# A change to a kernel

A Trainium2 kernel in raw Bass. Each change is traced through the code before it is run; then its result is given, and at the end why.

## The inputs

From the reference program:

~~~python
D_MODEL = 1024
BATCH = 1
SEQ = 128
DEPTH = 1
DEC_BATCH = 1
DEC_SEQ = 1024
PAST_LEN = 256
GRID_W = 64
MIX_WIDTH = D_MODEL
POOL_WIDTH = MIX_WIDTH // 4
POOL_WINDOWS = (2, 4, 8, 16)
N_POOL_GROUPS = len(POOL_WINDOWS)
POOL_GROUP = POOL_WIDTH // N_POOL_GROUPS
NA_WIDTH = MIX_WIDTH // 2
NA_HEAD_DIM = 64
NA_HEADS = NA_WIDTH // NA_HEAD_DIM
NA_ROWS = 8
NA_COLS = 16
Q_BLOCK = 128
DN_WIDTH = MIX_WIDTH - POOL_WIDTH - NA_WIDTH
DN_HEAD_DIM = 64
DN_HEADS = DN_WIDTH // DN_HEAD_DIM
DN_CONV = 4
DN_CHUNK = 64
N_EXPERTS = 16
N_EXPERT_GROUPS = 4
EXPERTS_PER_GROUP = N_EXPERTS // N_EXPERT_GROUPS
TOP_K = 2
D_EXPERT = 512
IN_SIZES = (POOL_WIDTH, NA_WIDTH, NA_WIDTH, NA_WIDTH, 3 * DN_WIDTH, DN_WIDTH, 2 * DN_HEADS, 2 * DN_HEADS)
IN_WIDTH = sum(IN_SIZES)
EPS = 1e-6
F32 = jnp.float32
kernel_name = 'hybrid_pool_natten_deltanet_moe_diffusion_step'
~~~

The reference program's inputs, by name, type and shape:

~~~text
x_prompt: float32 [1, 128, 1024]
x_sample: float32 [1, 1024, 1024]
cache_na_k: float32 [1, 1, 8, 256, 64]
cache_na_v: float32 [1, 1, 8, 256, 64]
state_dn: float32 [1, 1, 2, 4, 64, 64]
c: float32 [1, 1024]
c_ctx: float32 [1024]
norm1_g: float32 [1, 1024]
norm2_g: float32 [1, 1024]
w_ada: float32 [1, 1024, 6144]
b_ada: float32 [1, 6144]
w_in: float32 [1, 1024, 2832]
w_out: float32 [1, 1024, 1024]
w_pool: float32 [1, 4, 64, 64]
pool_scale: float32 [1, 256]
q_norm_g: float32 [1, 64]
k_norm_g: float32 [1, 64]
rpb: float32 [1, 8, 15, 31]
dn_conv_w: float32 [1, 4, 768]
dn_a_log: float32 [1, 2, 4]
dn_dt_bias: float32 [1, 2, 4]
dn_norm_g: float32 [1, 64]
w_router: float32 [1024, 16]
b_router: float32 [16]
w_gate: float32 [1, 16, 1024, 512]
w_up: float32 [1, 16, 1024, 512]
w_down: float32 [1, 16, 512, 1024]
~~~

## The kernel

This version passes the check below. Parts that the changes do not touch are left out, as marked.

~~~python
import concourse.bass as bass
# ... lines 2 to 7 stand in the diff
P = 128
D = 1024
KD = D // P
CTX, LAT = 128, 1024
N_TOK = CTX + LAT
NT = N_TOK // P
# ... lines 14 to 17 left out
PAST = 256
N_EXP, GRP, TOP = 16, 4, 2
FF = 512
EPS = 1e-6
NEG = -1e30
GRID = 64
RPB_W = 31
RPB_REP = 66
RPB_ROW = RPB_REP * RPB_W
POOL_PAD = 8
POOL_CTX = POOL_PAD
POOL_LAT = POOL_CTX + CTX + POOL_PAD
POOL_ROW = POOL_LAT + LAT + POOL_PAD
CONV_CTX = 1
# ... lines 32 to 37 stand in the diff
COL_Q = COL_POOL + POOL_W
COL_K = COL_Q + NA_W
COL_V = COL_K + NA_W
COL_DN = COL_V + NA_W
COL_Z = COL_DN + 3 * DN_W
CST = {}
_at = 0
for _name, _n in (("ident", P), ("tri_f", P), ("tri_b", P), ("block", P), ("strict_f", P), ("strict_b", P),
                  ("level_f", 6 * P), ("level_b", 6 * P), ("colmask", GRID), ("before", P), ("ones", P),
                  ("grid16", 16), ("token", NT), ("over_id", OVER)):
    CST[_name] = (_at, _n)
    _at += _n
CST_W = _at
# ... lines 51 to 56 stand in the diff
        n = 1
        for x in shape:
            n *= x
        assert at + n <= s.WORDS, (at, n)
        v = arena[:, at:at + n]
        if len(shape) == 2:
            v = v.rearrange("p (a b) -> p a b", a=shape[0])
# ... lines 64 to 69 stand in the diff
    s.ident, s.tri_f, s.tri_b, s.block = cst("ident"), cst("tri_f"), cst("tri_b"), cst("block")
    s.strict_f, s.strict_b = cst("strict_f"), cst("strict_b")
    s.level_f, s.level_b = cst("level_f", 6, P), cst("level_b", 6, P)
    s.colmask, s.before, s.ones = cst("colmask"), cst("before"), cst("ones")
    s.grid16, s.token, s.over_id = cst("grid16"), cst("token"), cst("over_id")
    at = CST_W
    s.mod_a1 = view(at, KD, 2); at += 16
    s.mod_b1 = view(at, KD, 2); at += 16
    s.gain1 = view(at, KD); at += 8
    s.gain2 = view(at, KD); at += 8
# ... lines 80 to 88 left out
    s.silu = view(B, KD, 2)
    s.cond = view(B + 16, KD, 2)
    s.mod = view(B + 32, 6 * D)
    s.ada_ring = [view(B + 32 + 6 * D + i * 4096, KD, 512) for i in range(4)]
    s.b_ada = view(B + 32 + 6 * D + 4 * 4096, 6 * D)
    s.hT = view(B, KD, N_TOK)
# ... lines 95 to 100 left out
    s.w_ring = [view(37876 + 4096 * i, KD * 512) for i in range(2)]
# ... lines 102 to 123 left out
    at = 28516
# ... lines 125 to 138 left out
    at = 37876
# ... lines 140 to 153 left out
    s.w_out = view(21604, KD, D)
# ... lines 155 to 157 left out
    s.h2T = view(27648, KD, N_TOK)
# ... lines 159 to 161 left out
    s.w_router = view(41984, KD, N_EXP)
# ... lines 163 to 165 left out
    at = 52000
# ... lines 167 to 172 left out
    at = 27648
# ... lines 174 to 181 left out
        s.route[name] = view(at, N_EXP); at += N_EXP
    s.over_cmp = view(at, OVER, N_EXP)
    s.we_ring = [view(3072 + 4096 * i, 4096) for i in range(6)]
    s.hg = [view(27648 + 2048 * i, 2, D) for i in range(2)]
    s.hgT = [view(31744 + 2048 * i, KD, CAP) for i in range(2)]
# ... lines 187 to 192 stand in the diff
    s.y_hi = [view(14336 + D * i, D) for i in range(2)]
    s.y_lo = [view(16384 + D * i, D) for i in range(2)]
    s.big_a = view(37876, NT * DN_W)
    s.big_b = view(37876 + NT * DN_W, NT * DN_W)
def stage_modulation(nc, s, d):
    sem = s.sem
    loaded, exp_done = sem("small_loaded"), sem("cond_exp_done")
    ada_in = [sem(f"ada_in{i}") for i in range(4)]
    silu_done, rows_done, copied = sem("silu_done"), sem("mod_rows_done"), sem("mod_rows_copied")
    stored, turned, chain = sem("mod_rows_stored"), sem("mod_turned"), sem("mod_chain")
    w_ada = d["w_ada"][0].rearrange("(k p) n -> p k n", p=P)
    NB = 6 * D // 512
    with nc.Block() as block:
        @block.sync
        def _(sp):
            sp.dma_start(s.cst, d["consts"]).then_inc(loaded, 16)
            with nc.allow_non_contiguous_dma(reason="small vectors onto partitions"):
# ... lines 210 to 212 left out
                for h in range(2):
                    rows = slice(h * HEAD, (h + 1) * HEAD)
                    sp.dma_start(s.qgain[rows, :], d["q_norm_g"].rearrange("a b -> b a")).then_inc(loaded, 16)
                    sp.dma_start(s.kgain[rows, :], d["k_norm_g"].rearrange("a b -> b a")).then_inc(loaded, 16)
# ... lines 217 to 229 left out
        def _(act):
            act.wait_ge(loaded, 16 * 11)
            nc.scalar.activation(s.silu, s.cond, ACT.Silu).then_inc(silu_done, 1)
        @block.vector
        def _(dve):
            nc.vector.memset(s.epsc, EPS)
            for n in range(NB):
# ... lines 237 to 239 left out
                cols = slice(n * 512, (n + 1) * 512)
                nc.vector.tensor_tensor(s.mod[0:2, cols], s.bank[n % 2][0:2, :], s.b_ada[0:2, cols],
# ... lines 242 to 244 left out
            tr = s.bank[2][:, 0:32].rearrange("p (v k c) -> p v k c", v=2, k=KD)
            nc.vector.tensor_copy(s.mod_b1, tr[:, 0])
            for c in range(2):
                nc.vector.scalar_tensor_tensor(s.mod_a1[:, :, c], tr[:, 1, :, c], 1.0, s.gain1, ALU.add, ALU.mult)
        @block.tensor
        def _(pe):
            pe.wait_ge(silu_done, 1)
            for n in range(NB):
# ... lines 253 to 255 left out
                for k in range(KD):
                    mm = nc.tensor.matmul(s.bank[n % 2][0:2, :], s.silu[:, k, :], s.ada_ring[n % 4][:, k, :],
                                          start=(k == 0), stop=(k == KD - 1))
                mm.then_inc(rows_done, 1)
            pe.wait_ge(copied, NB)
            for v in range(2):
                for k in range(KD):
                    at = (v * KD + k) * 2
                    tr = nc.tensor.transpose(s.bank[2][:, at:at + 2], s.mod[0:2, v * D + k * P:v * D + (k + 1) * P],
                                             s.ident[0:2, 0:2])
            tr.then_inc(turned, 1)
def stage_norm1(nc, s, d):
    sem = s.sem
    x_in = [sem(f"x_in{i}") for i in range(NT)]
    squared, std_done, rstd_done = sem("n1_squared"), sem("n1_std_done"), sem("n1_rstd_done")
    xn_ready, turned, act_out, dve_out = sem("xn_ready"), sem("xn_turned"), sem("n1_act_out"), sem("n1_dve_out")
    def place(t):
        return [s.bank[2 * (t % 2)], s.bank[2 * (t % 2) + 1]]
    with nc.Block() as block:
        @block.sync
        def _(sp):
            for t in range(NT):
                src = d["x_prompt"][0] if t == 0 else d["x_sample"][0, (t - 1) * P:t * P, :]
                sp.dma_start(s.x_all[:, t, :], src).then_inc(x_in[t], 16)
        @block.scalar
        def _(act):
# ... lines 282 to 286 left out
            for t in range(NT):
                act.wait_ge(turned, t + 1)
                c = 0 if t == 0 else 1
                for k in range(KD // 2):
                    ps = place(t)[k // 4][:, (k % 4) * P:(k % 4 + 1) * P]
                    nc.scalar.activation(s.hT[:, k, t * P:(t + 1) * P], ps, ACT.Identity, bias=s.mod_b1[:, k, c:c + 1],
                                         scale=s.mod_a1[:, k, c:c + 1]).then_inc(act_out, 1)
        @block.vector
        def _(dve):
# ... lines 296 to 305 left out
            for t in range(NT):
# ... lines 307 to 310 left out
                for k in range(KD // 2, KD):
                    ps = place(t)[k // 4][:, (k % 4) * P:(k % 4 + 1) * P]
                    nc.vector.tensor_scalar(s.hT[:, k, t * P:(t + 1) * P], ps, s.mod_a1[:, k, c:c + 1],
                                            s.mod_b1[:, k, c:c + 1], ALU.mult, ALU.add).then_inc(dve_out, 1)
        @block.tensor
        def _(pe):
            for t in range(NT):
                pe.wait_ge(xn_ready, t + 1)
                if t >= 2:
                    pe.wait_ge(act_out, 4 * (t - 1))
                    pe.wait_ge(dve_out, 4 * (t - 1))
                for k in range(KD):
                    tr = nc.tensor.transpose(place(t)[k // 4][:, (k % 4) * P:(k % 4 + 1) * P],
                                             s.xn_ring[t % 3][:, k * P:(k + 1) * P], s.ident)
                tr.then_inc(turned, 1)
def stage_project(nc, s, d):
    sem = s.sem
# ... lines 328 to 331 left out
    product, act_out, dve_out, padded, v_stored = sem("proj_product"), sem("proj_act_out"), sem("proj_dve_out"), sem("proj_padded"), s.out_sem["v_stored"]
# ... lines 333 to 335 left out
    for g, (col, width, kind) in enumerate(groups):
# ... lines 337 to 357 left out
    with nc.Block() as block:
        @block.sync
        def _(sp):
# ... lines 361 to 365 left out
            sp.wait_ge(act_out, last_v // 2 + 1)
            sp.wait_ge(dve_out, last_v // 2 + 1)
# ... lines 368 to 371 left out
        def _(pool):
# ... lines 373 to 378 left out
            for i in range(OVER):
                pool.dma_start(d["slot_rows"][(N_EXP * CAP) + i * P:(N_EXP * CAP) + (i + 1) * P, :], s.zero_rows).then_inc(rows_zeroed, 16)
            pool.wait_ge(rows_zeroed, 16 * OVER)
        @block.scalar
        def _(act):
            for i in range(0, len(units), 2):
                act.wait_ge(product, i + 1)
                nc.scalar.copy(units[i][3], out_of(i)).then_inc(act_out, 1)
        @block.vector
        def _(dve):
            for i in range(1, len(units), 2):
                dve.wait_ge(product, i + 1)
                nc.vector.tensor_copy(units[i][3], out_of(i)).then_inc(dve_out, 1)
        @block.tensor
        def _(pe):
            for i, (g, wc, (t0, n), _) in enumerate(units):
                if i == 0 or units[i - 1][0] != g:
                    pe.wait_ge(w_loaded[g % 2], 16 * (g // 2 + 1))
                if i >= 4:
                    pe.wait_ge(act_out if i % 2 == 0 else dve_out, (i - 4) // 2 + 1)
# ... lines 399 to 406 left out
                mm.then_inc(product, 1)
def stage_heads(nc, s, d):
    sem = s.sem
    cache_in, gain_in = sem("cache_in"), sem("kgain_row_in")
    squared, summed, std_done, r_done = sem("qk_squared"), sem("qk_summed"), sem("qk_std_done"), sem("qk_r_done")
    scaled, turned, out = sem("qk_scaled"), sem("qk_turned"), sem("qk_out")
# ... lines 413 to 415 left out
    with nc.Block() as block:
        @block.sync
        def _(sp):
            for i in range(2):
                rows = slice(i * P, (i + 1) * P)
                sp.dma_start(s.kc_tm[:, i, :].rearrange("p (h d) -> p h d", h=NA_H),
                             d["cache_na_k"][0, 0, :, rows, :].rearrange("h p d -> p h d")).then_inc(cache_in, 16)
# ... lines 423 to 479 left out
    rows, kh = LAT // GRID, 8
    for i in range(rows // 2):
        first = [min(max(r - kh // 2, 0), rows - kh) for r in (2 * i, 2 * i + 1)]
# ... lines 483 to 487 left out
    sem = s.sem
    bias_in, bias_ready = [sem(f"bias_in{i}") for i in range(2)], sem("bias_ready")
    scored, biased, neg_max, weighted = sem("at_scored"), sem("at_biased"), sem("at_neg_max"), sem("at_weighted")
    turned, act_out, dve_out = sem("at_turned"), sem("at_act_out"), sem("at_dve_out")
# ... lines 492 to 657 left out
    sem = s.sem
    small_in, chain, conv_done, silu_done = sem("dn_small_in"), sem("dn_chain"), sem("conv_done"), sem("conv_silu_done")
    turned, act_out, dve_out = sem("dn_turned"), sem("dn_act_out"), sem("dn_dve_out")
# ... lines 661 to 763 left out
def stage_dn_scan(nc, s, d):
    sem = s.sem
    both = lambda name: [sem(f"{name}_{x}") for x in "fb"]
    state_in, state_out, start = sem("state_in"), s.out_sem["state_out"], sem("dn_start")
    kb_ready, kv_ready, turned, cast, kbt = both("kb_ready"), both("kv_ready"), both("sc_turned"), both("qk_cast"), both("kbt")
# ... lines 769 to 778 left out
    W = 4 * P
# ... lines 780 to 787 left out
    with nc.Block() as block:
# ... lines 789 to 836 left out
        def _(dve):
# ... lines 838 to 845 left out
            for n in range(NT):
# ... lines 847 to 887 left out
                for j in range(2):
                    for r in dirs:
                        c = chunk_order(r)[j]
                        rows, b = slice(c * HEAD, (c + 1) * HEAD), s.bank[4 * r:4 * r + 4]
                        S = (s.S_ctx if n == 0 else s.S_lat)[0:HEAD, r]
# ... lines 893 to 896 left out
                    for r in dirs:
# ... lines 898 to 900 left out
                        S = (s.S_ctx if n == 0 else s.S_lat)[0:HEAD, r]
# ... lines 902 to 910 left out
        def _(pe):
            for n in range(NT):
                for r in dirs:
# ... lines 914 to 925 left out
                    tr.then_inc(turned[r], 1)
# ... lines 927 to 929 left out
                    mm.then_inc(spread[r], 1)
                for r in dirs:
# ... lines 932 to 934 left out
                    for h in range(4):
# ... lines 936 to 938 left out
                        mm = nc.tensor.matmul(b[2][:, cols], s.skT[r][0:HEAD, cols], s.sqT[r][0:HEAD, cols], start=True, stop=True)
                    mm.then_inc(gram[r], 1)
                for m in range(1, 6):
                    for r in dirs:
                        b = s.bank[4 * r:4 * r + 4]
                        pe.wait_ge(inv_ready[r], 6 * n + m)
                        for h in range(4):
                            cols = slice(h * P, (h + 1) * P)
                            mm = nc.tensor.matmul(b[0][:, cols], s.LT[r][:, cols], s.X[r][:, cols], start=True, stop=True)
                        mm.then_inc(y_done[r], 1)
                    for r in dirs:
                        b = s.bank[4 * r:4 * r + 4]
                        pe.wait_ge(y_ready[r], 5 * n + m)
                        for h in range(4):
                            cols = slice(h * P, (h + 1) * P)
                            if m < 5:
                                nc.tensor.matmul(b[1][:, cols], s.Z[r][:, cols], s.Y[r][:, cols], start=True, stop=True)
                            mm = nc.tensor.matmul(b[2][:, cols], s.Y[r][:, cols], s.Z[r][:, cols], start=True, stop=True)
                        mm.then_inc(dxz[r], 1)
                for r in dirs:
# ... lines 959 to 961 left out
                    for h in range(4):
                        cols, hd = slice(h * P, (h + 1) * P), slice(h * HEAD, (h + 1) * HEAD)
                        nc.tensor.matmul(b[0][0:HEAD, cols], s.kg[r][:, hd], s.Z[r][:, cols], start=True, stop=True)
                        mm = nc.tensor.matmul(b[1][:, hd], s.Z[r][:, cols], s.vb[r][:, hd], start=True, stop=True)
                    mm.then_inc(wu_done[r], 1)
                for j in range(2):
                    for r in dirs:
                        c = chunk_order(r)[j]
                        rows, b = slice(c * HEAD, (c + 1) * HEAD), s.bank[4 * r:4 * r + 4]
                        S = (s.S_ctx if n == 0 else s.S_lat)[0:HEAD, r]
# ... lines 972 to 976 left out
                        for h in range(4):
                            hd = slice(h * HEAD, (h + 1) * HEAD)
                            mm = nc.tensor.matmul(b[0][rows, hd], heads(s.swT[r])[0:HEAD, h, rows], S[:, h, :], start=True, stop=True)
                        mm.then_inc(ws_done[r], 1)
                    for r in dirs:
                        c = chunk_order(r)[j]
                        rows, b = slice(c * HEAD, (c + 1) * HEAD), s.bank[4 * r:4 * r + 4]
                        S = (s.S_ctx if n == 0 else s.S_lat)[0:HEAD, r]
# ... lines 985 to 989 left out
                        for h in range(4):
# ... lines 991 to 993 left out
                            mm = nc.tensor.matmul(b[3][0:HEAD, hd], s.kd[r][rows, hd], s.vn[r][rows, hd], start=True, stop=True)
                        mm.then_inc(step_done[r], 1)
def stage_dn_finish(nc, s, d):
    sem = s.sem
# ... lines 998 to 1000 left out
    with nc.Block() as block:
# ... lines 1002 to 1005 left out
        def _(act):
            nc.scalar.activation(s.big_a, s.o_dn.rearrange("p t c -> p (t c)"), ACT.Square).then_inc(squared, 1)
            nc.scalar.activation(s.big_b.rearrange("p (t c) -> p t c", t=NT), s.zba[:, :, 0:DN_W], ACT.Silu).then_inc(z_done, 1)
# ... lines 1009 to 1025 left out
def stage_pool(nc, s, d):
    sem = s.sem
# ... lines 1028 to 1033 left out
    with nc.Block() as block:
# ... lines 1035 to 1060 left out
        def _(pe):
            pe.wait_ge(pooled, 1)
            pe.wait_ge(wp_in, 64)
            for i, (c, (at, _, n)) in enumerate(units):
                for half in range(2):
                    rows = slice(half * HEAD, (half + 1) * HEAD)
                    mm = nc.tensor.matmul(s.bank[i][rows, 0:n], s.w_pool[rows, c, :], s.pooled[rows, c, at:at + n], start=True, stop=True)
                mm.then_inc(mapped, 1)
# ... lines 1069 to 1073 left out
def stage_turn_mix(nc, s, d):
    sem = s.sem
    turned, out = sem("mix_turned"), sem("mix_out")
    with nc.Block() as block:
        @block.tensor
        def _(pe):
            for t in range(NT):
                if t >= 4:
                    pe.wait_ge(out, t - 3)
                for c in range(2):
                    tr = nc.tensor.transpose(s.bank[t % 4][:, c * P:(c + 1) * P], s.o_dn[:, t, c * P:(c + 1) * P], s.ident)
                tr.then_inc(turned, 1)
# ... lines 1086 to 1091 left out
def stage_output(nc, s, d):
    sem = s.sem
    w_in, g_in, x_in = sem("w_out_in"), sem("g1_in"), [sem(f"xr_in{i}") for i in range(2)]
    product, gated, added = sem("out_product"), sem("out_gated"), sem("out_added")
    mix = [s.o_poolT[:, c] for c in range(2)] + [s.o_naT[:, c] for c in range(4)] + [s.o_dnT[:, c] for c in range(2)]
    with nc.Block() as block:
        @block.sync
        def _(sp):
            wv = d["w_out"][0].rearrange("(k p) n -> p k n", p=P)
            for half in range(2):
                sp.dma_start(s.w_out[:, :, half * 512:(half + 1) * 512], wv[:, :, half * 512:(half + 1) * 512]).then_inc(w_in, 16)
            for c in range(2):
                sp.dma_start(s.g1_row[:, c, :], d["mod_rows"][c:c + 1, 2 * D:3 * D].to_broadcast([P, D])).then_inc(g_in, 16)
            for t in range(NT):
                if t >= 2:
                    sp.wait_ge(added, t - 1)
                src = d["x_prompt"][0] if t == 0 else d["x_sample"][0, (t - 1) * P:t * P, :]
                sp.dma_start(s.xr_ring[t % 2], src).then_inc(x_in[t % 2], 16)
        @block.tensor
        def _(pe):
            pe.wait_ge(w_in, 32)
            for t in range(NT):
                if t >= 4:
                    pe.wait_ge(gated, t - 3)
                for half in range(2):
                    for k in range(KD):
                        mm = nc.tensor.matmul(s.bank[2 * (t % 4) + half], mix[k][:, t * P:(t + 1) * P],
                                              s.w_out[:, k, half * 512:(half + 1) * 512], start=(k == 0), stop=(k == KD - 1))
                mm.then_inc(product, 1)
# ... lines 1121 to 1129 left out
def stage_norm2(nc, s, d):
    sem = s.sem
    rows_in, squared, std_done, rstd_done, chain = [sem("n2_" + n) for n in ("in", "sq", "std", "rstd", "chain")]
    a_done, h_half, h_ready, h_stored = sem("n2_a"), sem("n2_half"), sem("h2_ready"), [sem(f"h2_stored{i}") for i in range(3)]
    turned, act_out, dve_out, zeroed = sem("h2_turned"), sem("h2_act_out"), sem("h2_dve_out"), sem("slots_zeroed")
    zero_set = sem("zero_set")
    logits_done = sem("logits_done")
    with nc.Block() as block:
        @block.sync
        def _(sp):
            for c in range(2):
                sp.dma_start(s.b2_row[:, c, :], d["mod_rows"][c:c + 1, 3 * D:4 * D].to_broadcast([P, D])).then_inc(rows_in, 16)
# ... lines 1142 to 1147 stand in the diff
                sp.wait_ge(h_ready, t + 1)
                sp.dma_start(d["h2_rows"][t * P:(t + 1) * P, :], s.h2_ring[t % 3]).then_inc(h_stored[t % 3], 16)
            for i in range(3):
                sp.wait_ge(h_stored[i], 16 * NT // 3)
            sp.wait_ge(zeroed, 16)
        @block.scalar
        def _(act):
# ... lines 1155 to 1158 left out
            for t in range(NT):
                act.wait_ge(turned, t + 1)
                nc.scalar.copy(s.h2T[:, 0:4, t * P:(t + 1) * P], s.bank[2 * (t % 2)].rearrange("p (a b) -> p a b", a=4)).then_inc(act_out, 1)
        @block.vector
        def _(dve):
# ... lines 1164 to 1181 left out
            for t in range(NT):
# ... lines 1183 to 1185 left out
                nc.vector.tensor_copy(s.h2T[:, 4:8, t * P:(t + 1) * P],
                                      s.bank[2 * (t % 2) + 1].rearrange("p (a b) -> p a b", a=4)).then_inc(dve_out, 1)
        @block.tensor
        def _(pe):
            for t in range(NT):
                pe.wait_ge(h_ready, t + 1)
                if t >= 2:
                    pe.wait_ge(act_out, t - 1)
                    pe.wait_ge(dve_out, t - 1)
                for k in range(KD):
                    tr = nc.tensor.transpose(s.bank[2 * (t % 2) + k // 4][:, (k % 4) * P:(k % 4 + 1) * P],
                                             s.h2_ring[t % 3][:, k * P:(k + 1) * P], s.ident)
                tr.then_inc(turned, 1)
            pe.wait_ge(act_out, NT)
            pe.wait_ge(dve_out, NT)
            pe.wait_ge(rows_in, 96)
            for t in range(NT):
                for k in range(KD):
                    mm = nc.tensor.matmul(s.bank[4][:, t * N_EXP:(t + 1) * N_EXP], s.h2T[:, k, t * P:(t + 1) * P],
                                          s.w_router[:, k, :], start=(k == 0), stop=(k == KD - 1))
            mm.then_inc(logits_done, 1)
def stage_route(nc, s, d):
    sem = s.sem
# ... lines 1209 to 1211 left out
    with nc.Block() as block:
# ... lines 1213 to 1236 left out
        def _(dve):
# ... lines 1238 to 1266 left out
            nc.vector.nop().then_inc(mask_ready, 1)
# ... lines 1268 to 1280 left out
            for k in range((N_TOK - CAP + P - 1) // P):
                link(nc.vector.tensor_scalar(R["o16"], R["total"], CAP + k * P + 0.5, None, ALU.is_gt))
                tt(R["over"], R["over"], R["o16"], ALU.add)
            link(nc.vector.tensor_tensor_scan(R["cum"], s.ones[:, 0:N_EXP], R["over"], 0.0, ALU.mult, ALU.add))
            tt(R["o16"], R["cum"], R["over"], ALU.subtract)
            link(nc.vector.tensor_scalar(R["o16"], R["o16"], float(P), float((N_EXP - 1) * CAP), ALU.mult, ALU.add))
            tt(R["o16"], R["o16"], s.grid16, ALU.subtract)
            link(nc.vector.tensor_scalar(R["tmp"], R["slot"], CAP - 0.5, None, ALU.is_gt))
# ... lines 1289 to 1294 left out
            tt(R["lo"], R["lo"], R["hi"], ALU.subtract)
# ... lines 1296 to 1298 left out
            nc.vector.nop().then_inc(slots_ready, 1)
# ... lines 1300 to 1302 left out
            tt(R["rank"], R["weight"], R["rank"], ALU.subtract)
            link(nc.vector.tensor_reduce(s.w_lo, t16(R["rank"]), AX.X, ALU.add))
            ex = R["rank"][:, 0:OVER].rearrange("p (a b) -> p a b", b=1)
            wide = s.over_cmp
            link(nc.vector.tensor_tensor(wide, R["cum"].unsqueeze(1).to_broadcast([P, OVER, N_EXP]),
                                         s.over_id.unsqueeze(2).to_broadcast([P, OVER, N_EXP]), ALU.is_le))
            link(nc.vector.tensor_reduce(R["tmp"][:, 0:OVER], wide, AX.X, ALU.add))
# ... lines 1310 to 1443 stand in the diff
    FB = FF // P
    Wv = [s.we_ring[j].rearrange("p (k n) -> p k n", n=(FF, FF, D)[j]) for j in range(3)]
    kinds = ("w_gate", "w_up", "w_down")
    sem = s.sem
    idx_in, w_in, rows_in, turned, out = sem("fu_idx"), sem("fu_w"), sem("fu_rows"), sem("fu_turned"), sem("fu_out")
    gate_up, silu_done, hid_ready, down, y_ready, stored = [sem("fu_" + n) for n in ("gate_up", "silu", "hid", "down", "y", "stored")]
    counted = [idx_in, w_in, turned, out, gate_up, silu_done, hid_ready, down, y_ready, stored]
    with nc.If(n_over > 0):
        with nc.Fori(0, OVER) as o:
            with nc.Block() as block:
                @block.sync
                def _(sp):
                    with nc.allow_non_contiguous_dma(reason="one token number per slot"):
                        sp.dma_start(s.further_idx, d["slot_token"][bass.ds(first + o * P, P), :]).then_inc(idx_in, 16)
                    e = sp.value_load(s.over_table[0:1, bass.ds(o, 1)], min_val=0, max_val=N_EXP - 1)
                    for j, kind in enumerate(kinds):
                        src = d[kind][0].rearrange("e (k p) n -> p (e k) n", p=P)
                        k = src.shape[1] // N_EXP
                        sp.dma_start(Wv[j], src[:, bass.ds(e * k, k), :]).then_inc(w_in, 16)
                    sp.wait_ge(y_ready, 4)
                    sp.dma_start(d["slot_rows"][bass.ds(first + o * P, P), :], s.y_ring[0]).then_inc(stored, 16)
                    sp.wait_ge(stored, 16)
                @block.gpsimd
                def _(pool):
                    pool.wait_ge(idx_in, 16)
                    nc.gpsimd.indirect_dma_start(out=s.hg[0][:, 0, :], out_offset=None, in_=d["h2_rows"],
# ... lines 1470 to 1472 left out
                def _(pe):
                    pe.wait_ge(rows_in, o * 16 + 16)
                    for k in range(KD):
                        tr = nc.tensor.transpose(s.bank[k // 4][:, (k % 4) * P:(k % 4 + 1) * P], s.hg[0][:, 0, k * P:(k + 1) * P], s.ident)
                    tr.then_inc(turned, 1)
                    pe.wait_ge(out, 2)
                    pe.wait_ge(w_in, 48)
                    for f in range(FB):
                        for j in range(2):
                            for k in range(KD):
                                mm = nc.tensor.matmul(s.bank[2 + f][:, j * P:(j + 1) * P], Wv[j][:, k, f * P:(f + 1) * P],
                                                      s.hgT[0][:, k, 0:P], start=(k == 0), stop=(k == KD - 1))
                        mm.then_inc(gate_up, 1)
                    pe.wait_ge(hid_ready, FB)
                    for half in range(2):
                        for f in range(FB):
                            mm = nc.tensor.matmul(s.bank[6 + half], s.hid[0][:, f, 0:P], Wv[2][:, f, half * 512:(half + 1) * 512],
                                                  start=(f == 0), stop=(f == FB - 1))
                    mm.then_inc(down, 1)
                @block.scalar
                def _(act):
                    act.wait_ge(turned, 1)
                    for half in range(2):
                        nc.scalar.copy(s.hgT[0][:, 4 * half:4 * half + 4, 0:P], s.bank[half].rearrange("p (a b) -> p a b", a=4)).then_inc(out, 1)
                    for f in range(FB):
                        act.wait_ge(gate_up, f + 1)
                        nc.scalar.activation(s.further_gate[:, f, :], s.bank[2 + f][:, 0:P], ACT.Silu).then_inc(silu_done, 1)
                @block.vector
                def _(dve):
                    for f in range(FB):
                        dve.wait_ge(silu_done, f + 1)
                        nc.vector.tensor_tensor(s.hid[0][:, f, 0:P], s.further_gate[:, f, :], s.bank[2 + f][:, P:2 * P], ALU.mult).then_inc(hid_ready, 1)
                    dve.wait_ge(down, 1)
                    for half in range(2):
                        nc.vector.tensor_copy(s.y_ring[0][:, half * 512:(half + 1) * 512], s.bank[6 + half]).then_inc(y_ready, 2)
# ... lines 1508 to 1511 left out
def stage_combine(nc, s, d):
    sem = s.sem
    g_in, in_hi, in_lo = sem("g2_in"), [sem(f"y_hi{i}") for i in range(2)], [sem(f"y_lo{i}") for i in range(2)]
    chain, ready, stored = sem("cb_chain"), sem("y_ready"), s.out_sem["y_out"]
    with nc.Block() as block:
        @block.sync
        def _(sp):
            for c in range(2):
                sp.dma_start(s.g2_row[:, c, :], d["mod_rows"][c:c + 1, 5 * D:6 * D].to_broadcast([P, D])).then_inc(g_in, 16)
            for t in range(NT):
                sp.wait_ge(ready, t + 1)
                dst = d["out_y_prompt"][0] if t == 0 else d["out_y_sample"][0, (t - 1) * P:t * P, :]
                sp.dma_start(dst, s.x1[:, t, :]).then_inc(stored, 16)
# ... lines 1525 to 1578 left out
def pool_counts():
    import numpy as np
    out = np.ones((P, 2, POOL_ROW), np.float32)
    for g, win in enumerate((2, 4, 8, 16)):
        for at, n in ((POOL_CTX, CTX), (POOL_LAT, LAT)):
# ... lines 1584 to 1590 left out
IN_SHAPES = {
    "x_prompt": (1, CTX, D), "x_sample": (1, LAT, D), "cache_na_k": (1, 1, NA_H, PAST, HEAD),
    "cache_na_v": (1, 1, NA_H, PAST, HEAD), "state_dn": (1, 1, 2, DN_H, HEAD, HEAD), "c": (1, D), "c_ctx": (D,),
    "norm1_g": (1, D), "norm2_g": (1, D), "w_ada": (1, D, 6 * D), "b_ada": (1, 6 * D), "w_in": (1, D, IN_W),
    "w_out": (1, D, D), "w_pool": (1, 4, HEAD, HEAD), "pool_scale": (1, POOL_W), "q_norm_g": (1, HEAD),
    "k_norm_g": (1, HEAD), "dn_conv_w": (1, 4, 3 * DN_W), "dn_a_log": (1, 2, DN_H), "dn_dt_bias": (1, 2, DN_H),
    "dn_norm_g": (1, HEAD), "w_router": (D, N_EXP), "b_router": (N_EXP,), "w_gate": (1, N_EXP, D, FF),
    "w_up": (1, N_EXP, D, FF), "w_down": (1, N_EXP, FF, D),
}
def declare(nc, inputs):
# ... lines 1601 to 1606 left out
    for name, a in own.items():
        a = np.ascontiguousarray(a)
        arrays[f"in_{name}"] = a
        d[name] = nc.dram_tensor(f"in_{name}", a.shape, F32, kind="ExternalInput").ap()
    outs = [("out_y_prompt", (1, CTX, D)), ("out_y_sample", (1, LAT, D)), ("out_k", (1, 1, NA_H, CTX, HEAD)),
            ("out_v", (1, 1, NA_H, CTX, HEAD)), ("out_state", (1, 1, 2, DN_H, HEAD, HEAD))]
    for name, shape in outs:
        d[name] = nc.dram_tensor(name, shape, F32, kind="ExternalOutput").ap()
    d["rpb_rows"] = nc.dram_tensor("rpb_rows", (NA_H * 15, RPB_ROW), F32).ap()
    d["mod_rows"] = nc.dram_tensor("mod_rows", (2, 6 * D), F32).ap()
    d["h2_rows"] = nc.dram_tensor("h2_rows", (N_TOK, D), F32).ap()
    d["slot_token"] = nc.dram_tensor("slot_token", (SLOTS, 1), U32).ap()
# ... lines 1619 to 1624 stand in the diff
    s.bank = [psum[:, 512 * i:512 * (i + 1)] for i in range(8)]
    s.pair = [psum[:, 1024 * i:1024 * (i + 1)] for i in range(4)]
    return arrays, d, [n for n, _ in outs], s
def run_stage(nc, s, d, stage):
    held = []
    def sem(name):
        held.append(nc.alloc_semaphore(name))
        return held[-1]
    s.sem = sem
# ... lines 1634 to 1645 left out
~~~

## The check

Each version is built for the chip and then run in the instruction-level simulator with its race detector on. The run must end, and the outputs must be finite and agree with the reference within bounds. A version can fail by a data race, a semaphore race, a deadlock, NaN or inf, wrong values, a read of memory that it has not written, or a refusal by the build. The simulator fills memory that was never written with NaN and refuses most reads of bytes that still belong to an earlier tile.

## Change 1, to the kernel above

~~~diff
--- before.py
+++ after.py
@@ -2,6 +2,7 @@
 from concourse import mybir
 F32 = mybir.dt.float32
 U32 = mybir.dt.uint32
+F32R = mybir.dt.float32r
 ALU = mybir.AluOpType
 ACT = mybir.ActivationFunctionType
 AX = mybir.AxisListType
@@ -32,6 +33,8 @@
 CONV_LAT = CONV_CTX + CTX + 2 + 1
 CONV_ROW = CONV_LAT + LAT + 2
 CAP = 256
+UNITS = 6
+UNIT_X, UNIT_H = 7, 6
 OVER = (2 * N_TOK - 2 * CAP) // P
 SLOTS = N_EXP * CAP + OVER * P
 COL_POOL = 0
@@ -51,6 +54,7 @@
 class Store:
     pass
 def views(nc, s):
+    base = (nc.sbuf_base + 31) // 32 * 32
     arena = nc.alloc_sbuf_tensor("arena", [P, s.WORDS], F32)
     s.arena = arena
     def view(at, *shape):
@@ -64,6 +68,12 @@
         elif len(shape) == 3:
             v = v.rearrange("p (a b c) -> p a b c", a=shape[0], b=shape[1])
         return v
+    def parts(name, at, *shape):
+        n = 1
+        for x in shape:
+            n *= x
+        v = nc.alloc_sbuf_tensor_at(name, [P, n], F32R, offset=base + 4 * at)[:, :]
+        return v.rearrange("p (a b) -> p a b", a=shape[0]) if len(shape) == 2 else v
     s.view = view
     s.cst = view(0, CST_W)
     cst = lambda name, *shape: view(CST[name][0], *(shape or (CST[name][1],)))
@@ -187,6 +197,16 @@
     s.hid = [view(35840 + 1024 * i, 4, CAP) for i in range(2)]
     s.sg = [view(37888 + 256 * i, CAP) for i in range(2)]
     s.y_ring = [view(38400 + 1024 * i, D) for i in range(3)]
+    s.unit_x = [view(3072 + 2048 * i, 2048) for i in range(UNIT_X)]
+    s.unit_low = [parts(f"unit_low{i}", 3072 + 2048 * i, 2048) for i in range(UNIT_X)]
+    s.unit_high = [parts(f"unit_high{i}", 17408 + 2048 * i, 2048) for i in range(UNIT_H)]
+    s.hg_rows = view(29696, 2, D)
+    s.hgT_high = parts("hgT_high", 31744, KD, CAP)
+    s.hgT_low = parts("hgT_low", 33792, KD, CAP)
+    s.hid_high = parts("hid_high", 35840, 4, CAP)
+    s.hid_low = parts("hid_low", 36864, 4, CAP)
+    s.hid_whole = [view(38400 + 256 * i, CAP) for i in range(2)]
+    s.y_rows = [view(38912 + 1024 * i, D) for i in range(3)]
     s.further_gate = view(41472, 4, P)
     s.further_idx = view(41984, 1).bitcast(U32)
     s.g2_row = view(12288, 2, D)
@@ -1142,6 +1162,8 @@
                 sp.dma_start(s.a2_row[:, c, :], d["mod_rows"][c:c + 1, 4 * D:5 * D].to_broadcast([P, D])).then_inc(rows_in, 16)
             sp.dma_start(s.n2_row, d["norm2_g"].to_broadcast([P, D])).then_inc(rows_in, 16)
             sp.dma_start(s.w_router, d["w_router"].rearrange("(k p) e -> p k e", p=P)).then_inc(rows_in, 16)
+            for j in range(UNIT_X):
+                load_unit(sp, s, d, j)
             sp.wait_ge(zero_set, 1)
             sp.dma_start(d["slot_token"].rearrange("(p a) b -> p (a b)", p=P), s.zero_slots).then_inc(zeroed, 16)
             for t in range(NT):
@@ -1310,134 +1332,204 @@
             link(nc.vector.tensor_scalar(R["tmp"][:, 0:OVER], R["tmp"][:, 0:OVER], float(N_EXP - 1), None, ALU.min))
             nc.vector.tensor_copy(s.over_table[:, 0:OVER], R["tmp"][:, 0:OVER])
             nc.vector.tensor_copy(s.over_table[:, OVER:OVER + 1], R["cum"][:, N_EXP - 1:N_EXP])
+def unit_source(d, j):
+    e, half = j // UNITS, (j % UNITS) // 2 % 2
+    kind = ("w_gate", "w_up", "w_gate", "w_up", "w_down", "w_down")[j % UNITS]
+    if kind == "w_down":
+        half = j % 2
+    src = d[kind][0, e].rearrange("(k p) n -> p k n", p=P)
+    k = src.shape[1] // 2
+    return src[:, half * k:(half + 1) * k, :]
+def load_unit(sp, s, d, j):
+    src = unit_source(d, j)
+    sp.dma_start(s.unit_x[j % UNIT_X].rearrange("p (k n) -> p k n", n=src.shape[2]), src).then_inc(s.unit_in[j % UNIT_X], 16)
 def stage_experts(nc, s, d):
     sem = s.sem
-    w_in = [sem(f"we_in{i}") for i in range(6)]
-    gathered, turned, act_out, dve_out = [sem(f"gathered{i}") for i in range(2)], sem("hg_turned"), sem("hg_act_out"), sem("hg_dve_out")
-    gate_up, silu_done, hid_ready, down_done = sem("gate_up"), sem("hid_silu"), sem("hid_ready"), sem("down_done")
+    high_done, low_done, first_half = sem("unit_high"), sem("unit_low"), sem("first_half")
+    gathered, turned, rows_high, rows_low = sem("gathered"), sem("hg_turned"), sem("rows_high"), sem("rows_low")
+    gate_up, silu_done, hid_done = sem("gate_up"), sem("hid_silu"), sem("hid_done")
+    hid_high, hid_low, down_done = sem("hid_high"), sem("hid_low"), sem("down_done")
     y_act, y_dve, y_stored = sem("y_act"), sem("y_dve"), [sem(f"y_stored{i}") for i in range(3)]
-    kinds = ("w_gate", "w_up", "w_down")
-    FB = FF // P
-    def place(e, j):
-        return (3 * e + j) % 6
+    FB, KH = FF // P, KD // 2
+    N_UNITS = UNITS * N_EXP
+    def high(j, n):
+        return s.unit_high[j % UNIT_H].rearrange("p (k n) -> p k n", n=n)
+    def low(j, n):
+        return s.unit_low[j % UNIT_X].rearrange("p (k n) -> p k n", n=n)
+    def multiplied(eng, j):
+        e, k = j // UNITS, j % UNITS
+        if k < 2:
+            eng.wait_ge(first_half, e + 1)
+        elif k < 4:
+            eng.wait_ge(gate_up, FB * (e + 1))
+        else:
+            eng.wait_ge(down_done, 2 * (e + 1))
     with nc.Block() as block:
         @block.sync
         def _(sp):
-            for e in range(N_EXP):
-                for j, kind in enumerate(kinds):
-                    if e >= 2:
-                        if kind == "w_down":
-                            sp.wait_ge(down_done, 2 * (e - 1))
-                        else:
-                            sp.wait_ge(gate_up, FB * (e - 1))
-                    src = d[kind][0, e].rearrange("(k p) n -> p k n", p=P)
-                    dst = s.we_ring[place(e, j)].rearrange("p (k n) -> p k n", n=src.shape[2])
-                    sp.dma_start(dst, src).then_inc(w_in[place(e, j)], 16)
+            for j in range(UNIT_X, N_UNITS):
+                multiplied(sp, j - UNIT_X)
+                load_unit(sp, s, d, j)
         @block.gpsimd
         def _(pool):
             for e in range(N_EXP):
-                if e >= 2:
-                    pool.wait_ge(turned, 2 * (e - 1))
+                if e >= 1:
+                    pool.wait_ge(turned, 2 * e)
                 for i in range(2):
-                    nc.gpsimd.indirect_dma_start(out=s.hg[e % 2][:, i, :], out_offset=None, in_=d["h2_rows"],
+                    nc.gpsimd.indirect_dma_start(out=s.hg_rows[:, i, :], out_offset=None, in_=d["h2_rows"],
                                                  in_offset=bass.IndirectOffsetOnAxis(ap=s.slot_idx[:, 2 * e + i:2 * e + i + 1], axis=0)
-                                                 ).then_inc(gathered[e % 2], 16)
+                                                 ).then_inc(gathered, 16)
         @block.scalar
         def _(act):
+            def split(j):
+                if j >= N_UNITS:
+                    return
+                act.wait_ge(s.unit_in[j % UNIT_X], 16 * (j // UNIT_X + 1))
+                if j >= UNIT_H:
+                    multiplied(act, j - UNIT_H)
+                nc.scalar.copy(s.unit_high[j % UNIT_H], s.unit_x[j % UNIT_X]).then_inc(high_done, 1)
             def turned_out(e):
                 for i in range(2):
                     act.wait_ge(turned, 2 * e + i + 1)
-                    if e >= 2:
-                        act.wait_ge(gate_up, FB * (e - 1))
-                    nc.scalar.copy(s.hgT[e % 2][:, 0:4, i * P:(i + 1) * P], s.bank[0].rearrange("p (a b) -> p a b", a=4)).then_inc(act_out, 1)
+                    for b in range(2):
+                        nc.scalar.copy(s.hgT_high[:, 4 * b:4 * b + 4, i * P:(i + 1) * P],
+                                       s.bank[2 * i + b].rearrange("p (a b) -> p a b", a=4)).then_inc(rows_high, 1)
+            def hid_split(u):
+                act.wait_ge(hid_done, u + 1)
+                nc.scalar.copy(s.hid_high[:, u % FB, :], s.hid_whole[u % 2]).then_inc(hid_high, 1)
+            split(0)
+            split(1)
             turned_out(0)
             for e in range(N_EXP):
+                for j in range(2, UNITS):
+                    split(UNITS * e + j)
                 for f in range(FB):
                     u = FB * e + f
                     act.wait_ge(gate_up, u + 1)
                     if u >= 2:
-                        act.wait_ge(hid_ready, u - 1)
-                    nc.scalar.activation(s.sg[u % 2], s.bank[2 + u % 2][:, 0:CAP], ACT.Silu).then_inc(silu_done, 1)
+                        act.wait_ge(hid_done, u - 1)
+                    nc.scalar.activation(s.sg[u % 2], s.bank[4 + f][:, 0:CAP], ACT.Silu).then_inc(silu_done, 1)
+                    if f >= 1:
+                        hid_split(u - 1)
+                hid_split(FB * e + FB - 1)
                 if e + 1 < N_EXP:
                     turned_out(e + 1)
+                split(UNITS * (e + 1))
+                split(UNITS * (e + 1) + 1)
                 for i in range(2):
                     v = 2 * e + i
                     act.wait_ge(down_done, v + 1)
                     if v >= 3:
                         act.wait_ge(y_stored[v % 3], 16 * (v // 3))
-                    nc.scalar.copy(s.y_ring[v % 3][:, 0:512], s.bank[4 + 2 * i]).then_inc(y_act, 1)
+                    nc.scalar.copy(s.y_rows[v % 3][:, 0:512], s.bank[2 * i]).then_inc(y_act, 1)
                     act.wait_ge(y_act, v + 1)
                     act.wait_ge(y_dve, v + 1)
-                    act.dma_start(d["slot_rows"][v * P:(v + 1) * P, :], s.y_ring[v % 3]).then_inc(y_stored[v % 3], 16)
+                    act.dma_start(d["slot_rows"][v * P:(v + 1) * P, :], s.y_rows[v % 3]).then_inc(y_stored[v % 3], 16)
             for i in range(3):
                 act.wait_ge(y_stored[i], 16 * len(range(i, 2 * N_EXP, 3)))
         @block.vector
         def _(dve):
+            def split(j):
+                if j >= N_UNITS:
+                    return
+                dve.wait_ge(high_done, j + 1)
+                nc.vector.tensor_tensor(s.unit_low[j % UNIT_X], s.unit_x[j % UNIT_X], s.unit_high[j % UNIT_H].bitcast(F32), ALU.subtract).then_inc(low_done, 1)
             def turned_out(e):
                 for i in range(2):
-                    dve.wait_ge(turned, 2 * e + i + 1)
-                    if e >= 2:
-                        dve.wait_ge(gate_up, FB * (e - 1))
-                    nc.vector.tensor_copy(s.hgT[e % 2][:, 4:8, i * P:(i + 1) * P], s.bank[1].rearrange("p (a b) -> p a b", a=4)).then_inc(dve_out, 1)
+                    for b in range(2):
+                        dve.wait_ge(rows_high, 4 * e + 2 * i + b + 1)
+                        cols = slice(i * P, (i + 1) * P)
+                        nc.vector.tensor_tensor(s.hgT_low[:, 4 * b:4 * b + 4, cols], s.bank[2 * i + b].rearrange("p (a b) -> p a b", a=4),
+                                                s.hgT_high[:, 4 * b:4 * b + 4, cols].bitcast(F32), ALU.subtract).then_inc(rows_low, 1)
+            def hid_split(u):
+                dve.wait_ge(hid_high, u + 1)
+                nc.vector.tensor_tensor(s.hid_low[:, u % FB, :], s.hid_whole[u % 2], s.hid_high[:, u % FB, :].bitcast(F32),
+                                        ALU.subtract).then_inc(hid_low, 1)
+            split(0)
+            split(1)
             turned_out(0)
             for e in range(N_EXP):
+                for j in range(2, UNITS):
+                    split(UNITS * e + j)
                 for f in range(FB):
                     u = FB * e + f
                     dve.wait_ge(silu_done, u + 1)
-                    if e >= 2 and f == 0:
-                        dve.wait_ge(down_done, 2 * (e - 1))
-                    nc.vector.tensor_tensor(s.hid[e % 2][:, f, :], s.sg[u % 2], s.bank[2 + u % 2][:, CAP:2 * CAP], ALU.mult).then_inc(hid_ready, 1)
+                    if u >= 2:
+                        dve.wait_ge(hid_low, u - 1)
+                    nc.vector.tensor_tensor(s.hid_whole[u % 2], s.sg[u % 2], s.bank[4 + f][:, CAP:2 * CAP], ALU.mult).then_inc(hid_done, 1)
+                    if f >= 1:
+                        hid_split(u - 1)
+                hid_split(FB * e + FB - 1)
                 if e + 1 < N_EXP:
                     turned_out(e + 1)
+                split(UNITS * (e + 1))
+                split(UNITS * (e + 1) + 1)
                 for i in range(2):
                     v = 2 * e + i
                     dve.wait_ge(down_done, v + 1)
                     if v >= 3:
                         dve.wait_ge(y_stored[v % 3], 16 * (v // 3))
-                    nc.vector.tensor_copy(s.y_ring[v % 3][:, 512:1024], s.bank[5 + 2 * i]).then_inc(y_dve, 1)
+                    nc.vector.tensor_copy(s.y_rows[v % 3][:, 512:1024], s.bank[2 * i + 1]).then_inc(y_dve, 1)
         @block.tensor
         def _(pe):
+            def three(out, w, x, first, last):
+                nc.tensor.matmul(out, w[0], x[0], start=first, stop=False)
+                nc.tensor.matmul(out, w[0], x[1], start=False, stop=False)
+                return nc.tensor.matmul(out, w[1], x[0], start=False, stop=last)
             def turn(e):
+                pe.wait_ge(gathered, 32 * (e + 1))
                 for i in range(2):
-                    v = 2 * e + i
-                    if i == 0:
-                        pe.wait_ge(gathered[e % 2], 32 * (e // 2 + 1))
-                    if v >= 1:
-                        pe.wait_ge(act_out, v)
-                        pe.wait_ge(dve_out, v)
+                    if e >= 2:
+                        pe.wait_ge(y_act, 2 * (e - 2) + i + 1)
+                        pe.wait_ge(y_dve, 2 * (e - 2) + i + 1)
                     for k in range(KD):
-                        tr = nc.tensor.transpose(s.bank[k // 4][:, (k % 4) * P:(k % 4 + 1) * P], s.hg[e % 2][:, i, k * P:(k + 1) * P], s.ident)
+                        tr = nc.tensor.transpose(s.bank[2 * i + k // 4][:, (k % 4) * P:(k % 4 + 1) * P],
+                                                 s.hg_rows[:, i, k * P:(k + 1) * P], s.ident)
                     tr.then_inc(turned, 1)
+            def gate_up_half(e, h):
+                j = UNITS * e + 2 * h
+                pe.wait_ge(low_done, j + 2)
+                order = [(k, f) for k in range(KH) for f in range(FB)] if h == 0 else [(k, f) for f in range(FB) for k in range(KH)]
+                for k, f in order:
+                    for w in range(2):
+                        cols = slice(f * P, (f + 1) * P)
+                        kk = h * KH + k
+                        mm = three(s.bank[4 + f][:, w * CAP:(w + 1) * CAP], (high(j + w, FF)[:, k, cols], low(j + w, FF)[:, k, cols]),
+                                   (s.hgT_high[:, kk, :], s.hgT_low[:, kk, :]), (kk, w) == (0, 0), (kk, w) == (KD - 1, 1))
+                    if h == 1 and k == KH - 1:
+                        mm.then_inc(gate_up, 1)
+                if h == 0:
+                    mm.then_inc(first_half, 1)
+            def down(e):
+                j = UNITS * e + 4
+                pe.wait_ge(low_done, j + 2)
+                for i in range(2):
+                    rows = slice(i * P, (i + 1) * P)
+                    if e + 1 < N_EXP:
+                        pe.wait_ge(rows_low, 4 * (e + 1) + 2 * (i + 1))
+                    elif e >= 1:
+                        pe.wait_ge(y_act, 2 * (e - 1) + i + 1)
+                        pe.wait_ge(y_dve, 2 * (e - 1) + i + 1)
+                    for f in range(FB):
+                        if i == 0:
+                            pe.wait_ge(hid_high, FB * e + f + 1)
+                            pe.wait_ge(hid_low, FB * e + f + 1)
+                        for half in range(2):
+                            cols = slice(half * 512, (half + 1) * 512)
+                            mm = three(s.bank[2 * i + half], (s.hid_high[:, f, rows], s.hid_low[:, f, rows]),
+                                       (high(j + f // 2, D)[:, f % 2, cols], low(j + f // 2, D)[:, f % 2, cols]), f == 0, f == FB - 1)
+                    mm.then_inc(down_done, 1)
             turn(0)
             for e in range(N_EXP):
-                pe.wait_ge(act_out, 2 * e + 2)
-                pe.wait_ge(dve_out, 2 * e + 2)
-                W = [s.we_ring[place(e, j)].rearrange("p (k n) -> p k n", n=(FF, FF, D)[j]) for j in range(3)]
-                for j in range(2):
-                    pe.wait_ge(w_in[place(e, j)], 16 * (e // 2 + 1))
-                for f in range(FB):
-                    u = FB * e + f
-                    if u >= 2:
-                        pe.wait_ge(hid_ready, u - 1)
-                    for j in range(2):
-                        for k in range(KD):
-                            mm = nc.tensor.matmul(s.bank[2 + u % 2][:, j * CAP:(j + 1) * CAP], W[j][:, k, f * P:(f + 1) * P],
-                                                  s.hgT[e % 2][:, k, :], start=(k == 0), stop=(k == KD - 1))
-                    mm.then_inc(gate_up, 1)
+                pe.wait_ge(rows_high, 4 * (e + 1))
+                pe.wait_ge(rows_low, 4 * (e + 1))
+                if e >= 1:
+                    pe.wait_ge(hid_done, FB * e)
+                gate_up_half(e, 0)
+                gate_up_half(e, 1)
                 if e + 1 < N_EXP:
                     turn(e + 1)
-                pe.wait_ge(w_in[place(e, 2)], 16 * (e // 2 + 1))
-                pe.wait_ge(hid_ready, FB * (e + 1))
-                for i in range(2):
-                    v = 2 * e + i
-                    if e >= 1:
-                        pe.wait_ge(y_act, v - 1)
-                        pe.wait_ge(y_dve, v - 1)
-                    for half in range(2):
-                        for f in range(FB):
-                            mm = nc.tensor.matmul(s.bank[4 + 2 * i + half], s.hid[e % 2][:, f, i * P:(i + 1) * P],
-                                                  W[2][:, f, half * 512:(half + 1) * 512], start=(f == 0), stop=(f == FB - 1))
-                    mm.then_inc(down_done, 1)
+                down(e)
 def stage_further(nc, s, d):
     n_over = nc.values_load(s.over_table[0:1, OVER:OVER + 1], min_val=0, max_val=OVER)
     first = N_EXP * CAP
@@ -1619,6 +1711,7 @@
     d["slot_rows"] = nc.dram_tensor("slot_rows", (SLOTS, D), F32).ap()
     s = Store()
     s.out_sem = {name: nc.alloc_semaphore(name) for name in ("v_stored", "kn_stored", "state_out", "y_out")}
+    s.unit_in = [nc.alloc_semaphore(f"unit_in{i}") for i in range(UNIT_X)]
     s.WORDS = 53120
     views(nc, s)
     psum = nc.alloc_psum_tensor("psum", [P, 8 * 512], F32)
~~~

### Trace

1. Hunks in order.
   - F32R, UNITS=6, UNIT_X=7 and UNIT_H=6 are added.
   - `base` and `parts` place F32R tensors over the arena's bytes.
   - New views are `unit_x`/`unit_low` at 3072, `unit_high` at 17408, `hg_rows`, `hgT_high/low`, `hid_high/low`, `hid_whole` and `y_rows`.
   - `stage_norm2` issues seven weight loads early.
   - `stage_experts` is rewritten with split operands, three matmuls per product and PSUM banks 0-3 and 4-7.
   - `unit_in`, seven persistent semaphores, is allocated in the setup.

2. Layout in words.
   - `unit_x` is 3072 + 7·2048 = 17408, and `unit_high` ends at 17408 + 6·2048 = 29696.
   - `hg_rows` ends at 31744, `hgT_high` at 33792 and `hgT_low` at 35840.
   - `hid_high` ends at 36864, `hid_low` at 37888 and `sg` at 38400.
   - `hid_whole` ends at 38912, and `y_rows` at 38912 + 3072 = 41984.
   - Nothing inside the stage overlaps except `unit_low` on `unit_x`, by design. `y_rows[2]` covers `further_gate` (41472), which is written only in the later stage. The `alloc_sbuf_tensor_at` tensors lie within the arena and add no space.

3. Does the early load hit live data in norm2? It writes 3072..17408. Printed norm2 views are `h2T` at 27648..36864 and `w_router` at 41984. The mix operands of `stage_output` belong to an earlier block. The places of `a2_row`, `b2_row`, `n2_row`, `h2_ring` and `x1` are left out, so an overlap there cannot be tested. `x1` must outlive the old `we_ring` (3072..27648), so it is not in this range. The routing scratch starts at 27648. This remains a residual risk.

4. Are the shapes right? Gate/up has src.shape[1] = 8, k = 4, 4·512 = 2048. Down has 4, k = 2, 2·1024 = 2048. Halves: j%6 = 0,1 gives 0; 2,3 gives 1; 4,5 gives j%2 = 0,1, and 6e is even, so parity holds. `down` reads `high(j + f // 2, D)[:, f % 2, cols]`, matching. `load_unit` is a module function, defined before any stage runs.

5. Load ring. Loads j = 0..6 come from norm2. Load 7 waits `multiplied(0)`: first_half ≥ 1. Load 11 reuses unit 4 and waits down_done ≥ 2. Load 95 reuses 88 (e=14, k=4) and waits down_done ≥ 30. PE multiplied those units only after `pe.wait_ge(low_done, j + 2)`, so the ACT read and DVE in-place write are behind too. Each `unit_in` semaphore has one DMA in flight, because the previous count was consumed by the ACT split before PE could multiply. No mixed increments.

6. Split. ACT copies F32 to F32R high; DVE waits `high_done, j + 1` and subtracts into the same bytes it reads. Input and output addresses coincide element for element. The Trainium skill's VectorE page gives an fp32 tensor_tensor only the 1× mode, so there is no two-port half-ahead write. `unit_high[j%6]` is rewritten after `multiplied(act, j - 6)`, which covers PE and, through low_done, DVE. Both operands of each matmul were written as F32R, low parts included.

7. Deadlock in the splits? At e=0 units 2..5 need no high-slot wait and their loads were prefetched. Then split(6) needs unit_in[6] (prefetched) and first_half ≥ 1. split(7) needs load 7, also first_half ≥ 1. Both come after ACT has seen gate_up = 4. At e=7, split(46) needs down_done ≥ 14, which ACT waited for at the end of e=6. split(48) needs load 48, which reuses 41 (e=6, k=5), down_done ≥ 14, again met. At e=15, split(96) returns. No cycle.

8. Gate/up accumulation. Both w columns share bank 4+f and their matmuls interleave. Would the second group's start clear the first? Start is true only for `(kk, w) == (0, 0)`. In half 0, k=0, f=0, the w=0 start clears the bank's bits; its second and third matmuls accumulate; w=1 finds clear bits, overwrites, then accumulates. That is the PSUM page's idiom of one `first_mm` per bank with disjoint columns. Later k and half 1 only add. The stop flag lands on w=1 only, and the PSUM page says last_mm has no observable effect. The next e starts after `pe.wait_ge(hid_done, FB * e)`, behind both readers of banks 4..7.

9. Banks 0-3.
   - turn(0), then turn(1) after rows_high/low ≥ 4.
   - down(0) i=0 waits rows_low ≥ 4+2 = 6, i=1 waits 8: both readers of those banks finished.
   - turn(2) waits y_act/y_dve ≥ 1, then 2: down(0) evacuated.
   - down(15) waits y ≥ 29 and 30, namely down(14).
   - ACT and DVE read the same bank only in sequence: DVE waits `rows_high` for that bank, and ACT moves to the next. For outputs ACT takes 2i, DVE 2i+1. In the hidden loop ACT may read bank 4+f+1 while DVE reads 4+f. No collision.

10. Hidden values. ACT silu0, silu1, hid_split(0) waiting hid_done 1. DVE hid0, hid1, hid_split(0) waiting hid_high 1. hid2 waits hid_low 1, and silu2 waits hid_done 1. It drains at u=3. `hid_high` slots are rewritten in e+1 after each engine waited down_done 2e+2. `hgT_*` is rewritten after ACT saw gate_up 4(e+1), and DVE follows through silu_done and rows_high.

11. Gather. Gather 1 waits turned ≥ 2; turn(1) waits gathered ≥ 64, all four DMAs. The single buffer is protected at e=15 by turned ≥ 30. Output rows: v=3 waits y_stored[0] ≥ 16 on both engines; ACT issues the store after y_act and y_dve v+1. The final wait covers 11, 11 and 10 stores, and 3 semaphores hold them apart.

12. Accuracy: high·high + high·low + low·high drops only the low·low term, so results stay close to fp32. Operand legality: DVE takes one PSUM input plus one SBUF input, and bitcasts keep four bytes. N is 256 or 512, within one bank.

13. Weighing: every printed wait closes. The riskiest access is the early load to 3072..17408 in norm2, whose possible neighbours are unprinted; inside the experts it is the ring reuse, closed by `multiplied(sp, j - UNIT_X)`. The forecast is a pass, with a data race in norm2 as the main alternative.

Verdict before the run: it passes the check (chance of passing: 77 in 100).

### Result

The version passed the check.

## Why change 1 passed

A near version failed with a data race:

~~~text
RaceCondition: Single-core race (core 0)
WRITE(arena) without proper synchronization with prior op READ(unit_low0_49) which is PE instruction #4388, but this WRITE is only synchronized with PE instructions through #4385. The current op is SDMA packets on HWDGE queue of SP (qSPDynamicHW) engines 0,1,2,3,4,5,6,7,8,9,10,11,12,13,14,15 (#118 on engine 0).
Prior Instruction I-12401 :  PE Matmult out=[dt.float32@psum_set+2048:[[4096, 128], [1, 256]]] in=[dt.float32r@hgT_high_62_set:[[2048, 128], [1, 256]], dt.float32r@unit_low0_49_set:[[2048, 128], [1, 128]]] start_tensor_calc=False stop_tensor_calc=False tile_size=(128, 128) tile_position=(0, 0) 
[cut]
~~~

From that version to this one (the hunks that bear on the fault; one other is left out):

~~~diff
--- before.py
+++ after.py
@@ -1346,5 +1346,5 @@
 def stage_experts(nc, s, d):
     sem = s.sem
-    high_done, low_done, unit_used = sem("unit_high"), sem("unit_low"), sem("unit_used")
+    high_done, low_done, first_half = sem("unit_high"), sem("unit_low"), sem("first_half")
     gathered, turned, rows_high, rows_low = sem("gathered"), sem("hg_turned"), sem("rows_high"), sem("rows_low")
     gate_up, silu_done, hid_done = sem("gate_up"), sem("hid_silu"), sem("hid_done")
@@ -1357,9 +1357,17 @@
     def low(j, n):
         return s.unit_low[j % UNIT_X].rearrange("p (k n) -> p k n", n=n)
+    def multiplied(eng, j):
+        e, k = j // UNITS, j % UNITS
+        if k < 2:
+            eng.wait_ge(first_half, e + 1)
+        elif k < 4:
+            eng.wait_ge(gate_up, FB * (e + 1))
+        else:
+            eng.wait_ge(down_done, 2 * (e + 1))
     with nc.Block() as block:
         @block.sync
         def _(sp):
             for j in range(UNIT_X, N_UNITS):
-                sp.wait_ge(unit_used, j - UNIT_X + 1)
+                multiplied(sp, j - UNIT_X)
                 load_unit(sp, s, d, j)
         @block.gpsimd
@@ -1379,5 +1387,5 @@
                 act.wait_ge(s.unit_in[j % UNIT_X], 16 * (j // UNIT_X + 1))
                 if j >= UNIT_H:
-                    act.wait_ge(unit_used, j - UNIT_H + 1)
+                    multiplied(act, j - UNIT_H)
                 nc.scalar.copy(s.unit_high[j % UNIT_H], s.unit_x[j % UNIT_X]).then_inc(high_done, 1)
             def turned_out(e):
@@ -1491,5 +1499,6 @@
                     if h == 1 and k == KH - 1:
                         mm.then_inc(gate_up, 1)
-                nc.tensor.nop().then_inc(unit_used, 2)
+                if h == 0:
+                    mm.then_inc(first_half, 1)
             def down(e):
                 j = UNITS * e + 4
@@ -1511,5 +1520,4 @@
                                        (high(j + f // 2, D)[:, f % 2, cols], low(j + f // 2, D)[:, f % 2, cols]), f == 0, f == FB - 1)
                     mm.then_inc(down_done, 1)
-                nc.tensor.nop().then_inc(unit_used, 2)
             turn(0)
             for e in range(N_EXP):
~~~

The weak place is the reuse of the weight rings, seven slots of `unit_x`/`unit_low` and six of `unit_high`. An SP load into the first or an ACT copy into the second may overwrite a slot only when PE's matmuls on it have completed.

Here `multiplied` waits on `first_half`, `gate_up` or `down_done`, and each is raised by a matmul through `mm.then_inc`. Load 7, into slot 0, waits for `first_half` ≥ 1, raised by the last matmul of half 0.

The near version instead waited on `unit_used`, raised by `nc.tensor.nop().then_inc(unit_used, 2)`. The message names an SP DMA writing `arena` against PE #4388, which reads `unit_low0_49`; the write was ordered only through PE #4385. The operands fit the third matmul of `three`, into bank 4 (f = 0, w = 0). The DMA is likely load 7.

The deciding rule is from the Trainium skill's PSUM page: a nop is a sequencer instruction, so its increment can fire while the matmul is in flight. An increment on the matmul marks completion, and matmuls complete in program order, so the last one covers the half. The message agrees. The near version's harm on a chip is not run.

The trace in hindsight. The forecast was right. Step 5 decided it, with `multiplied` guarding unit 0 for load 7 (`first_half` ≥ 1), unit 4 for load 11 (`down_done` ≥ 2) and unit 88 for load 95 (`down_done` ≥ 30); all recount correctly. It did not say why those counts mean completion: each increment sits on a matmul, the very point on which the near version failed. 

Step 3 rested on left-out lines for `a2_row`, `b2_row`, `n2_row`, `h2_ring` and `x1`. The pass settles, in the simulator, its doubt about the early loads into 3072..17408, which step 13 kept as the main alternative.

To carry over. When a new semaphore raised by TensorE frees a buffer that TensorE reads, check that its increment is attached to the last matmul reading the buffer, to a later matmul or to a drain, or comes behind a wait or an explicit drain that covers that matmul, and not to a bare trailing nop, as well as checking the counts.
